# A change to a kernel

A Trainium2 kernel in Tile for eight cores. Each change is traced through the code before it is run; then its result is given, and at the end why.

## The inputs

From the reference program:

~~~python
D_MODEL = 1024
BATCH = 1
SEQ = 256
DEPTH = 1
ATT_HEADS = 8
HEAD_DIM = 64
ATT_WIDTH = ATT_HEADS * HEAD_DIM
MOBA_BLOCK = 256
MOBA_TOPK = 3
Q_CHUNK = 64
ATT_SCALE = 1.0 / math.sqrt(HEAD_DIM)
SSM_WIDTH = D_MODEL // 2
SSM_GROUP = 16
SSM_GROUPS = SSM_WIDTH // SSM_GROUP
SSM_STATE = 64
DT_MIN = 1e-3
DT_MAX = 1e-1
D_FF = 2816
N_ADA = 9
EPS = 1e-6
NEG = -1e30
IN_SPLITS = [ATT_WIDTH, 2 * ATT_WIDTH, 3 * ATT_WIDTH, 3 * ATT_WIDTH + SSM_WIDTH,
             3 * ATT_WIDTH + SSM_WIDTH + D_MODEL]
IN_COLS = 3 * ATT_WIDTH + SSM_WIDTH + 2 * D_MODEL
kernel_name = "hybrid_moba_s5_macaron_adaln"
_first_inputs = setup_float32
_narrow_inputs = setup_float32
~~~

The reference program's inputs, by name, type and shape, before any split over the cores:

~~~text
x: bfloat16 [1, 256, 1024]
c: bfloat16 [1, 1024]
w_ada: bfloat16 [1, 1024, 9216]
b_ada: bfloat16 [1, 9216]
norm_ffn1: bfloat16 [1, 1024]
w_ffn1_in: bfloat16 [1, 1024, 5632]
w_ffn1_out: bfloat16 [1, 2816, 1024]
norm_mix: bfloat16 [1, 1024]
w_in: bfloat16 [1, 1024, 4096]
lam_re: bfloat16 [1, 32, 64]
lam_im: bfloat16 [1, 32, 64]
log_dt: bfloat16 [1, 32]
ssm_b_re: bfloat16 [1, 32, 64, 16]
ssm_b_im: bfloat16 [1, 32, 64, 16]
ssm_c_re: bfloat16 [1, 32, 16, 64]
ssm_c_im: bfloat16 [1, 32, 16, 64]
ssm_d: bfloat16 [1, 512]
w_glu: bfloat16 [1, 512, 512]
b_glu: bfloat16 [1, 512]
w_br_att: bfloat16 [1, 512, 1024]
w_br_ssm: bfloat16 [1, 512, 1024]
w_out: bfloat16 [1, 1024, 1024]
norm_ffn2: bfloat16 [1, 1024]
w_ffn2_in: bfloat16 [1, 1024, 5632]
w_ffn2_out: bfloat16 [1, 2816, 1024]
norm_final: bfloat16 [1024]
~~~

## The kernel

This version passes the check below. Parts that the changes do not touch are left out, as marked.

~~~python
import contextlib
import math
import numpy as np
import concourse.bass as bass
from concourse import mybir
F32 = mybir.dt.float32
BF = mybir.dt.bfloat16
A = mybir.AluOpType
ACTF = mybir.ActivationFunctionType
X = mybir.AxisListType.X
ENG = mybir.EngineType
D = 1024
NH = 352
KD = 8
L = 4
EPS = 1e-6
NKV = 8 + 65
ALL8 = ("core_a", "core_b", "hbm")
SHARED = {"fg", "fth", "fth1", "fa1", "fu", "cm", "send", "gth", "q"}
KORD = (0, 4, 1, 5, 2, 6, 3, 7)
HID = ((0, 128), (128, 128), (256, 96))
def input_shard_spec():
# ... lines 23 to 37 left out
def _bf16(a):
    import ml_dtypes
    return np.asarray(a).astype(ml_dtypes.bfloat16)
def _own_table():
    t = np.zeros((8, 128, 9), dtype=np.float32)
    for r in range(8):
        t[r, :, r] = 1.0
        t[r, :, 8] = 2.0 ** (-(r + 1))
    return t
def _rel_table():
    p = np.arange(128)[:, None]
    k0 = np.arange(128)[None, :]
    k1 = np.arange(256)[None, :]
    ra = np.where(k0 <= p, k0 - p, -1e33)
    rb = np.where(k1 <= p + 128, k1 - (p + 128), -1e33)
    return _bf16(np.concatenate([ra, rb], axis=1).astype(np.float32))
def kernel(tc, ins, outs):
    nc = tc.nc
    PE, V, S, P, SP = nc.tensor, nc.vector, nc.scalar, nc.gpsimd, nc.sync
    out = outs[0]
    RG = [list(range(8))]
# ... lines 59 to 63 left out
    with contextlib.ExitStack() as es:
        W = es.enter_context(tc.sbuf_pool(name="w", bufs=1))
        T = es.enter_context(tc.sbuf_pool(name="tmp", bufs=3))
        psA = es.enter_context(tc.psum_pool(name="psA", bufs=3))
        psB = es.enter_context(tc.psum_pool(name="psB", bufs=2))
        psC = es.enter_context(tc.psum_pool(name="psC", bufs=2))
        psD = es.enter_context(tc.psum_pool(name="psD", bufs=1))
        cnt = [0]
        def sb(shape, dt=F32, name=None):
            cnt[0] += 1
            if name in SHARED:
                return T.tile(shape, dt, name=f"{name}_{cnt[0]}", tag=name)
            return W.tile(shape, dt, name=f"{name or 't'}_{cnt[0]}", tag=f"{name or 't'}_{cnt[0]}")
        def ps(pool, shape, dt=F32):
            cnt[0] += 1
            tag = {id(psA): "A", id(psB): "B", id(psC): "C", id(psD): "D"}[id(pool)]
            return pool.tile(shape, dt, name=f"ps{tag}_{cnt[0]}", tag=tag)
        def mm(o, l, r, start, stop):
            return PE.matmul(o, l, r, start=start, stop=stop, skip_group_check=True)
        es.enter_context(tc.manual_schedule(engines={ENG.PE, ENG.DVE, ENG.Activation, ENG.Pool, ENG.SP}))
        r0 = sb([128, 8, 2], F32, "r0")
        r1 = sb([128, 8, 3], F32, "r1")
        r2 = sb([128, 8, 4], F32, "r2")
        rE1 = [sb([128, 8, 128], BF, "rE1") for _ in range(2)]
        rE2 = [sb([128, 8, 128], BF, "rE2") for _ in range(2)]
        rE2s = [sb([128, 8, 1], F32, "rE2s") for _ in range(2)]
        rA = [sb([128, 4, 128], BF, "rA") for _ in range(2)]
# ... lines 91 to 96 left out
        rE7s = [sb([128, 8, 1], F32, "rE7s") for _ in range(2)]
        bufs = [r0, r1, r2] + rE1 + rE2 + rE2s + rA + rS + rE4 + rE5 + rE5s + rE6 + rE7 + rE7s
        c_sb = sb([128, 8], BF, "c")
        SP.dma_start(out=c_sb[:], in_=ins["c"][0].rearrange("(p k) -> p k", p=128))
        x_sb = sb([128, 2, D], BF, "x")
        for h in range(2):
            S.dma_start(out=x_sb[:, h, :], in_=ins["x"][0, h * 128:h * 128 + 128, :])
        spid = SP.partition_id()
        def wcols(w, c0, n):
            return w[0].rearrange("(k p) c -> p k c", p=128)[:, :, bass.ds(c0, n)]
        ada_src = ins["w_ada"][0].rearrange("(p k) c -> p k c", p=128)
        wad = [sb([128, 8, n], BF, "wada") for n in (256, 384, 512)]
        def load_ada(i, c0, n):
            for k in range(0, 8, 4):
                SP.dma_start(out=wad[i][:, k:k + 4, :], in_=ada_src[:, k:k + 4, bass.ds(spid * n + c0, n)])
        load_ada(0, 0, 256)
        own = sb([128, 9], F32, "own")
        def load_ffn_in(w, step):
            t = sb([128, KD, 2, NH], BF, "wfi")
            src = w[0].rearrange("(k p) (u c) -> p k u c", p=128, u=2)
            for k, n in step:
                if n == 1:
                    SP.dma_start(out=t[:, k, :, :], in_=src[:, k, :, bass.ds(spid * NH, NH)])
                else:
                    for u in range(2):
                        SP.dma_start(out=t[:, k:k + n, u, :], in_=src[:, k:k + n, u, bass.ds(spid * NH, NH)])
            return t
        def load_ffn_out(w):
            t = sb([128, 3, D], BF, "wfo")
            SP.dma_start(out=t[:, 0:2, :], in_=w[0, 0:256, :].rearrange("(k p) d -> p k d", p=128))
            SP.dma_start(out=t[0:96, 2, :], in_=w[0, 256:352, :])
            return t
        wfi1 = load_ffn_in(ins["w_ffn1_in"], [(kk, 1) for kk in KORD])
        SP.dma_start(out=own[:], in_=odram[bass.ds(spid, 1), :, :].rearrange("o p c -> p (o c)"))
        wfo1 = load_ffn_out(ins["w_ffn1_out"])
        load_ada(1, 2048, 384)
        xo_sb = sb([128, 2, 128], BF, "xo")
        SP.dma_start(out=xo_sb[:], in_=ins["x"][0].rearrange("(h p) d -> p h d", p=128)[:, :, bass.ds(spid * 128, 128)])
        win = sb([128, KD, 576], BF, "win")
        for dst, c0, n in ((64, 1536 + spid * 64, 64), (128, spid * 64, 64), (192, 512 + spid * 64, 64),
                           (256, 1024 + spid * 64, 64), (320, 2048 + spid * 128, 128), (448, 3072 + spid * 128, 128)):
            SP.dma_start(out=win[:, :, dst:dst + n], in_=wcols(ins["w_in"], c0, n))
        rel = sb([128, 384], BF, "rel")
        SP.dma_start(out=rel[:], in_=rdram[:, :])
        load_ada(2, 5120, 512)
        wglu = sb([128, 4, 512], BF, "wglu")
        for b in range(4):
            SP.dma_start(out=wglu[:, b, :], in_=ins["w_glu"][0].rearrange("(R b c) f -> b R c f", R=8, b=4)[b])
        wbra = sb([128, 4, 128], BF, "wbra")
        wbrs = sb([128, 4, 128], BF, "wbrs")
        for t, w in ((wbra, "w_br_att"), (wbrs, "w_br_ssm")):
            for b in range(4):
                SP.dma_start(out=t[:, b, :], in_=ins[w][0].rearrange("(R b c) f -> b R c f", R=8, b=4)[b])
        bglu = sb([1, 512], BF, "bglu")
        SP.dma_start(out=bglu[:], in_=ins["b_glu"][0:1, :])
        wout = sb([128, KD, 128], BF, "wout")
        SP.dma_start(out=wout[:], in_=ins["w_out"][0].rearrange("(k p) c -> p k c", p=128))
        nfb = sb([128, 128], BF, "nfb")
        SP.dma_start(out=nfb[:], in_=ins["norm_final"].rearrange("(o d) -> o d", o=1)[:, bass.ds(spid * 128, 128)].partition_broadcast(128))
        wfi2 = load_ffn_in(ins["w_ffn2_in"], ((0, 2), (2, 2), (4, 2), (6, 2)))
        wfo2 = load_ffn_out(ins["w_ffn2_out"])
        idb = sb([128, 128], BF, "idb")
        S.dma_start(out=idb[:], in_=idram[:, :])
        prm = sb([128, 6], BF, "prm")
        kv = sb([128, NKV], F32, "kv")
        tpar = sb([104, 128], BF, "tpar")
        P.dma_start(out=tpar[0:72, :], in_=ins["b_ada"][0].rearrange("(r d) -> r d", d=128))
        P.dma_start(out=tpar[72:80, :], in_=ins["norm_ffn1"][0].rearrange("(r d) -> r d", d=128))
        for g2 in range(2):
            P.dma_start(
                out=prm[64 * g2:64 * g2 + 64, 4:6],
                in_=ins["log_dt"][0:1].rearrange("o (j g) -> o g j", g=2)[:, g2, :].partition_broadcast(64),
            )
        P.dma_start(out=prm[:, 0:2], in_=ins["lam_re"][0].rearrange("(j g) p -> (g p) j", j=2))
        P.dma_start(out=prm[:, 2:4], in_=ins["lam_im"][0].rearrange("(j g) p -> (g p) j", j=2))
        P.dma_start(out=kv[:], in_=kdram[0:1, :].partition_broadcast(128))
        P.dma_start(out=tpar[96:104, :], in_=ins["norm_final"].rearrange("(r d) -> r d", d=128))
        P.dma_start(out=tpar[80:88, :], in_=ins["norm_mix"][0].rearrange("(r d) -> r d", d=128))
        P.dma_start(out=tpar[88:96, :], in_=ins["norm_ffn2"][0].rearrange("(r d) -> r d", d=128))
        b_sb = sb([128, 2, 2, 16], BF, "bsb")
        cc_sb = sb([16, 2, 2, 2, 64], BF, "ccsb")
        dcol = sb([128, 1], BF, "dcol")
        ones_b = sb([128, 512], BF, "ones_b")
        V.memset(ones_b[:], 1.0)
        dpt = ps(psD, [128, 512])
        def warm(n):
            for _ in range(n):
                mm(dpt[:], ones_b[:, 0:128], ones_b[:], True, True)
        warm(14)
        onef = sb([128, 128], F32, "onef")
        V.memset(onef[:], 1.0)
# ... lines 188 to 193 left out
        Cblk = sb([128, 2, 2, 64], BF, "Cblk")
# ... lines 195 to 197 left out
        semi = [0]
        def xch(dst, src, repeat=None, rearrange=None, sizes=None):
            sem = cc.sems[semi[0]]
            semi[0] += 1
            kw = dict(repeat=repeat) if repeat else dict(rearrange=rearrange)
            inc = cc.remote_dma_broadcast_einops(dst[:], src, remote_sem=sem, sizes=sizes, **kw)
            cc.wait_inc(sem, inc, acquire=[dst[:]])
        AG = "R p f -> S p R f"
        cth = sb([128, 8], F32, "cth")
# ... lines 207 to 220 left out
        P.tensor_tensor(rs1[:], ms1[:], half[:, 0:2], A.pow)
        def ada_part(i, nj, rbuf):
            p = ps(psC, [128, nj])
            for j in range(nj):
                for k in range(8):
                    mm(p[:, j:j + 1], wad[i][:, k, j * 128:j * 128 + 128], csl[:, k:k + 1], k == 0, k == 7)
            e = sb([128, nj], F32, "e")
            V.tensor_copy(e[:], p[:])
            xch(rbuf, e[:], repeat=AG)
# ... lines 230 to 234 left out
        P.dma_start(out=b_sb[:, 0], in_=ins["ssm_b_re"][0].rearrange("(j g) p c -> (g p) j c", j=2))
        P.dma_start(out=b_sb[:, 1], in_=ins["ssm_b_im"][0].rearrange("(j g) p c -> (g p) j c", j=2))
        P.dma_start(out=cc_sb[:, 0], in_=ins["ssm_c_re"][0].rearrange("(j g) c p -> c j g p", j=2))
        P.dma_start(out=cc_sb[:, 1], in_=ins["ssm_c_im"][0].rearrange("(j g) c p -> c j g p", j=2))
# ... lines 239 to 243 left out
        pT = sb([128, 104], F32, "pT")
# ... lines 245 to 259 left out
        MAGIC = 12582912.0
# ... lines 261 to 275 left out
        for k in KORD:
# ... lines 277 to 279 left out
            else:
                S.activation(hT[k][:], src, ACTF.Identity, scale=gs0[:, k:k + 1], bias=m0[:, k:k + 1])
        def rs_sum(recv):
            p = ps(psC, [128, 128])
            for R in range(8):
                mm(p[:], idb[:], recv[:, R, :], R == 0, R == 7)
            return p
        def send_norm(xn, gcol, rx, rsx):
            pay = sb([128, 128], BF, "pay")
            V.tensor_scalar(pay[:], xn, gcol, None, A.mult)
            xch(rx, pay[:], repeat=AG)
            sq = sb([128, 128], BF, "sq")
            S.activation(sq[:], xn, ACTF.Square)
            sp = ps(psC, [128, 1])
            mm(sp[:], sq[:], ones_b[:, 0:1], True, True)
            spay = sb([128, 1], F32, "spay")
            V.tensor_scalar(spay[:], sp[:], 1.0 / D, EPS / 8, A.mult, A.add)
            xch(rsx, spay[:], repeat=AG)
        def norm_a(rsx, std):
            ms = sb([128, 1], F32, "msr")
            V.tensor_reduce(ms[:], rsx[:, :, 0], X, A.add)
            rs = sb([128, 1], F32, "rsr")
            P.tensor_tensor(rs[:], ms[:], half[:, 0:1], A.pow)
            stdb = None
            if std:
                stdb = sb([128, 1], BF, "stdb")
                V.tensor_tensor(stdb[:], ms[:], rs[:], A.mult)
            dg = sb([128, 128], F32, "dg")
            V.tensor_scalar(dg[:], idf[:], rs[:], None, A.mult)
            return dg, stdb
        def norm_b(dgs, rbc, srow):
            dg, stdb = dgs
            bp = ps(psC, [128, 256])
            if stdb is not None:
                mm(bp[0:1, 128:256], stdb[:], idb[:], True, True)
            mm(bp[:, 0:128], onef[:], dg[:], True, True)
            if stdb is not None:
                S.copy(srow, bp[0:1, 128:256])
            S.copy(rbc, bp[:, 0:128])
        TR = sb([128, 2, 2, 2, 65], F32, "TR")
        TU = sb([128, 2, 2, 2, 65], F32, "TU")
# ... lines 321 to 323 left out
        P.tensor_scalar(TR[:, 1, 0], s65, -1.0, 0.0, A.mult, A.add)
        P.tensor_copy(TR[:, 1, 1], c65)
        P.tensor_copy(TU[:, 0, 0], c65)
        P.tensor_scalar(TU[:, 0, 1], s65, -1.0, 0.0, A.mult, A.add)
        P.tensor_copy(TU[:, 1, 0], s65)
        P.tensor_copy(TU[:, 1, 1], c65)
        ctp = ps(psC, [128, 2, 2, 16], BF)
        for ri in range(2):
            for j in range(2):
                PE.transpose(ctp[:, ri, j, :], cc_sb[:, ri, j].rearrange("c g p -> c (g p)"), idb[0:16, 0:16])
        cT = sb([128, 2, 2, 16], F32, "cT")
        V.tensor_copy(cT[:], ctp[:])
        for j in range(2):
            for g2 in range(2):
                hp = slice(64 * g2, 64 * g2 + 64)
                c0 = 16 * (2 * j + g2)
                P.tensor_copy(Cblk[hp, 0, j, c0:c0 + 16], cT[hp, 0, j])
                P.tensor_scalar(Cblk[hp, 1, j, c0:c0 + 16], cT[hp, 1, j], -1.0, 0.0, A.mult, A.add)
        gu1 = [ps(psA, [128, 2, 256]) for _ in HID]
        for k in KORD:
            for i, (o, n) in enumerate(HID):
                for u in range(2):
                    mm(gu1[i][:n, u, :], wfi1[:, k, u, o:o + n], hT[k][:], k == 0 and u == 0, k == KD - 1)
        ar = sb([128, 2, 8], F32, "ar")
        ai = sb([128, 2, 8], F32, "ai")
# ... lines 349 to 367 left out
        tm = [sb([128, 2, 16], F32, "tm") for _ in range(2)]
        fre = q3[:].unsqueeze(2).broadcast_to([128, 2, 16])
        fim = q5[:].unsqueeze(2).broadcast_to([128, 2, 16])
        V.tensor_tensor(tm[0][:], b_sb[:, 0], fre, A.mult)
# ... lines 372 to 376 left out
        def cmul(out_re, out_im, ure, uim, are, aim, neg_im):
            shp = [128, 2, 4, 16]
            ub = [u.unsqueeze(2).broadcast_to(shp) for u in (ure, uim)]
            ab = [a.unsqueeze(3).broadcast_to(shp) for a in (are, aim)]
            t = [sb(shp, F32, f"cmul{i}") for i in range(4)]
            V.tensor_tensor(t[0][:], ub[0], ab[0], A.mult)
            V.tensor_tensor(t[1][:], ub[1], ab[1], A.mult)
            V.tensor_tensor(t[2][:], ub[0], ab[1], A.mult)
            V.tensor_tensor(t[3][:], ub[1], ab[0], A.mult)
            V.tensor_tensor(out_re, t[0][:], t[1][:], A.subtract)
            if neg_im:
                V.scalar_tensor_tensor(out_im, t[2][:].rearrange("p a b c -> p (a b c)"), -1.0, t[3][:].rearrange("p a b c -> p (a b c)"), A.mult, A.subtract)
            else:
                V.tensor_tensor(out_im, t[2][:], t[3][:], A.add)
        Gc = sb([128, 2, 2, 4, 16], BF, "Gc")
        cmul(Gc[:, 0], Gc[:, 1], bb[:, 0], bb[:, 1], ar[:, :, 0:4], ai[:, :, 0:4], False)
        for j in range(2):
            for g2 in range(2):
                hp = slice(64 * g2, 64 * g2 + 64)
                c0 = 16 * (2 * j + g2)
                P.tensor_copy(Gblk[hp, :, j, 0:4, c0:c0 + 16], Gc[hp, :, j])
        d0 = sb([128, 2, 2, 33], F32, "d0")
        for ri in range(2):
            V.tensor_copy(d0[:, ri], mag[:, :, 7:8].broadcast_to([128, 2, 33]))
        V.memset(d0[:, :, :, 0:1], 0.0)
        x0T = sb([128, 256], F32, "x0T")
        x1 = [sb([128, 128], F32, "x1") for _ in range(2)]
        ada1 = sb([128, 24], F32, "ada1")
        acts = [sb([128, 3, 128], BF, "act") for _ in range(2)]
        def evac(send, yps):
            S.copy(send[:, 0:4, :], yps[0][:])
            V.tensor_copy(send[:, 4:8, :], yps[1][:])
        for h in range(2):
            hs = slice(h * 128, h * 128 + 128)
            for i, (o, n) in enumerate(HID):
                th = sb([128, 128], BF, "fth1")
                S.activation(th[:n], gu1[i][:n, 0, hs], ACTF.Silu)
                V.tensor_tensor(acts[h][:n, i, :], th[:n], gu1[i][:n, 1, hs], A.mult)
        warm(1)
        ada_part(1, 3, r1)
        for h in range(2):
            send = sb([128, 8, 128], BF, "send")
            yps = []
            for mh in range(2):
                yp = ps(psB, [128, 4, 128])
                yps.append(yp)
                for m4 in range(4):
                    m = mh * 4 + m4
                    for i, (o, n) in enumerate(HID):
                        mm(yp[:, m4, :], wfo1[:n, i, m * 128:m * 128 + 128], acts[h][:n, i, :], i == 0, i == 2)
            evac(send, yps)
            xch(rE1[h], send[:], rearrange="R p S f -> S p R f")
        dum = sb([1, 1], F32, "dum")
        S.activation(dum[:], hpi[0:1, :], ACTF.Exp)
        tp = ps(psC, [128, 256], BF)
        for h in range(2):
            PE.transpose(tp[:, h * 128:h * 128 + 128], xo_sb[:, h, :], idb[:])
        S.copy(x0T[:], tp[:])
        nown = sb([128, 3], F32, "nown")
        ntm = sb([128, 3, 8], F32, "ntm")
        ohb = own[:, 0:8].unsqueeze(1)
        V.tensor_tensor(ntm[:], pT[:, 80:104].rearrange("p (n k) -> p n k", k=8), ohb.broadcast_to([128, 3, 8]), A.mult)
        V.tensor_reduce(nown[:], ntm[:], X, A.add)
        V.tensor_tensor(ada1[:], r1[:].rearrange("p r j -> p (r j)"), pT[:, 16:40], A.add)
        a1t = sb([128, 3, 8], F32, "a1t")
        a1o = sb([128, 3], F32, "a1o")
        V.tensor_tensor(a1t[:], ada1[:].rearrange("p (v k) -> p v k", k=8), ohb.broadcast_to([128, 3, 8]), A.mult)
        sh2b = sb([128, 8], BF, "sh2b")
        V.tensor_copy(sh2b[:], ada1[:, 8:16])
        V.tensor_reduce(a1o[:], a1t[:], X, A.add)
        gt1 = sb([128, 1], F32, "gt1")
        V.tensor_scalar(gt1[:], a1o[:, 0:1], 0.5, None, A.mult)
        gsc2 = sb([128, 1], F32, "gsc2")
        V.scalar_tensor_tensor(gsc2[:], a1o[:, 2:3], 1.0, nown[:, 0:1], A.add, A.mult)
        zin = [sb([128, 4, 33], F32, "zin") for _ in range(2)]
        z = [sb([128, 4, 33], F32, "z") for _ in range(2)]
        V.memset(zin[0][:, :, 0:1], 0.0)
        rbc2 = sb([128, 256], F32, "rbc2")
        srow2 = [sb([1, 128], BF, "srow") for _ in range(2)]
        qT = [sb([64, 128], BF, "qT") for _ in range(2)]
        kT = sb([64, 256], BF, "kT")
        vt = sb([128, 2, 64], BF, "vt")
        u2 = [sb([128, 2, 32], BF, "u2") for _ in range(2)]
        gth = [sb([128, 2, 128], BF, "gthm") for _ in range(2)]
        tsg = [sb([128, 128], F32, "tsg") for _ in range(2)]
        gr = [sb([128, 2, 128], BF, "gr") for _ in range(2)]
        shr = sb([1, 256], BF, "shr")
        shc = sb([128, 3], F32, "shc")
        st = [dict(), dict()]
        def rb(h):
            return rbc2[:, h * 128:h * 128 + 128]
        def mix_x1(h):
            p = rs_sum(rE1[h])
            V.scalar_tensor_tensor(x1[h][:], p[:], gt1[:], x0T[:, h * 128:h * 128 + 128], A.mult, A.add)
            send_norm(x1[h][:], gsc2[:], rE2[h], rE2s[h])
        def shift2():
            p = ps(psB, [1, 192])
            for k in range(KD):
                mm(p[:], sh2b[:, k:k + 1], win[:, k, 64:256], k == 0, k == KD - 1)
            S.copy(shr[:, 64:256], p[:])
            S.copy(shr[:, 0:64], p[:, 0:64])
            pc = ps(psB, [128, 3])
            for j, (c0, n) in enumerate(((256, 64), (320, 128), (448, 128))):
                for k in range(KD):
                    mm(pc[:n, j:j + 1], win[:, k, c0:c0 + n], sh2b[:, k:k + 1], k == 0, k == KD - 1)
            V.tensor_copy(shc[0:64, 0:1], pc[0:64, 0:1])
            V.tensor_scalar(shc[:, 1:3], pc[:, 1:3], 0.5, None, A.mult)
        def mA(h):
            X2 = rE2[h]
            up = ps(psA, [128, 128])
            for k in range(KD):
                mm(up[:], win[:, k, 0:128], X2[:, k, :], k == 0, False)
            dgs = norm_a(rE2s[h], True)
            qk = ps(psA, [128, 128])
            st[h]["qk"] = qk
            for k in range(KD):
                mm(qk[:], win[:, k, 128:256], X2[:, k, :], k == 0, False)
            vp = ps(psC, [128, 64])
            for k in range(KD):
                mm(vp[:], X2[:, k, :], win[:, k, 256:320], k == 0, k == KD - 1)
            norm_b(dgs, rb(h), srow2[h][:])
            mm(up[:], shr[:, 0:128], srow2[h][:], False, True)
            mm(qk[:], shr[:, 128:256], srow2[h][:], False, True)
            for ip in range(2):
                hp = slice(64 * ip, 64 * ip + 64)
                V.tensor_tensor(
                    u2[h][hp],
                    up[hp].rearrange("p (m q i) -> p i q m", q=2, i=2)[:, ip],
                    rb(h)[hp].rearrange("p (m q i) -> p i q m", q=2, i=2)[:, ip],
                    A.mult,
                )
            S.copy(vt[:, h, :], vp[:])
        def mB(h):
            wp = ps(psB, [128, 4, 32])
            for ri in range(2):
                for j in range(2):
                    for q in range(2):
                        mm(wp[:, ri * 2 + j, :], WinT[:, q, ri, j, :], u2[h][:, q, :], q == 0, q == 1)
            Pm = sb([128, 2, 4, 32], F32, "Pm")
            lo = 32 * h
            V.tensor_tensor(
                Pm[:], wp[:].unsqueeze(1).broadcast_to([128, 2, 4, 32]),
                TR[:, :, :, :, 1 + lo:33 + lo].rearrange("p a r j m -> p a (r j) m"), A.mult)
            V.tensor_tensor(zin[h][:, :, 1:33].rearrange("p (a j) m -> p a j m", a=2), Pm[:, :, 0:2, :], Pm[:, :, 2:4, :], A.add)
            V.tensor_tensor_scan(
                z[h][:].rearrange("p a m -> p (a m)"), d0[:].rearrange("p r j m -> p (r j m)"),
                zin[h][:].rearrange("p a m -> p (a m)"), 0.0, A.mult, A.add)
            if h == 0:
                V.tensor_copy(zin[1][:, :, 0:1], z[0][:, :, 32:33])
            Qm = sb([128, 2, 4, 32], F32, "Qm")
            V.tensor_tensor(
                Qm[:], z[h][:, :, 0:32].unsqueeze(1).broadcast_to([128, 2, 4, 32]),
                TU[:, :, :, :, lo:32 + lo].rearrange("p a r j m -> p a (r j) m"), A.mult)
            Xs = sb([128, 2, 2, 32], BF, "Xs")
            V.tensor_tensor(Xs[:], Qm[:, :, 0:2, :], Qm[:, :, 2:4, :], A.add)
            st[h]["Xs"] = Xs
        def mC(h):
            qk = st[h]["qk"]
            gp = ps(psA, [128, 2, 128])
            for g in range(2):
                for k in range(KD):
                    mm(gp[:, g], win[:, k, 320 + 128 * g:448 + 128 * g], rE2[h][:, k, :], k == 0, k == KD - 1)
            V.scalar_tensor_tensor(qT[h][:], qk[0:64], 0.125, rb(h)[0:64], A.mult, A.mult)
            V.tensor_tensor(kT[:, h * 128:h * 128 + 128], qk[64:128], rb(h)[64:128], A.mult)
            V.tensor_tensor(gr[h][:], gp[:], rb(h).unsqueeze(1).broadcast_to([128, 2, 128]), A.mult)
        def mD(h):
            nk = 128 * (h + 1)
            Xs = st[h]["Xs"]
            sp = ps(psB, [128, 256])
            mm(sp[:, :nk], qT[h][:], kT[:, :nk], True, True)
            yp = ps(psC, [128, 2, 32])
            for qi in range(2):
                for qs in range(qi + 1):
                    mm(yp[:, qi, :], Dm[:, qi - qs, :], u2[h][:, qs, :], qs == 0, False)
                for ri in range(2):
                    for j in range(2):
                        mm(yp[:, qi, :], CAblk[:, ri, j, 2 * qi:2 * qi + 2, :].rearrange("p s c -> p (s c)"), Xs[:, ri, j, :],
                           False, ri == 1 and j == 1)
            ypf = yp[:].rearrange("p q m -> p (q m)")
            g1 = sb([128, 64], F32, "g1")
            S.activation(g1[:], ypf, ACTF.Square)
            sc = sb([128, 256], F32, "sc")
            rl = rel[:, 0:128] if h == 0 else rel[:, 128:384]
            V.scalar_tensor_tensor(sc[:, :nk], rl, own[:, 8:9], sp[:, :nk], A.mult, A.add)
            g2 = sb([128, 64], F32, "g2")
            V.tensor_scalar(g2[:], g1[:], 0.044715, 1.0, A.mult, A.add)
            nmx = sb([128, 1], F32, "nmx")
            V.tensor_reduce(nmx[:], sc[:, :nk], X, A.max, negate=True)
            g3 = sb([128, 64], F32, "g3")
            V.tensor_tensor(g3[:], g2[:], ypf, A.mult)
            g4 = sb([128, 64], F32, "g4")
            S.activation(g4[:], g3[:], ACTF.Tanh, scale=math.sqrt(2 / math.pi))
            pr = sb([128, 256], BF, "pr")
            sm = sb([128, 1], F32, "sm")
            S.activation(pr[:, :nk], sc[:, :nk], ACTF.Exp, bias=nmx[:], accum_out=sm[:])
            yg = sb([128, 64], BF, "yg")
            V.scalar_tensor_tensor(yg[:], g4[:], 1.0, ypf, A.add, A.mult)
            xch(rS[h], yg[:], repeat="R (b c) f -> S (R c) b f", sizes={"c": 16})
            V.reciprocal(sm[:], sm[:])
            pn = sb([128, 256], BF, "pn")
            V.scalar_tensor_tensor(pn[:, :nk], pr[:, :nk], sm[:], rbc2[:, :nk], A.mult, A.mult)
            st[h]["pn"] = pn
        def mE(h):
            nk = 128 * (h + 1)
            pn = st[h]["pn"]
            pt = ps(psB, [128, 256], BF)
            for kb in range(h + 1):
                PE.transpose(pt[:, kb * 128:kb * 128 + 128], pn[:, kb * 128:kb * 128 + 128], idb[:])
            pts = sb([128, 256], BF, "pts")
            V.tensor_copy(pts[:, :nk], pt[:, :nk])
            yt = ps(psC, [64, 128])
            for kb in range(h + 1):
                mm(yt[:], vt[:, kb, :], pts[:, kb * 128:kb * 128 + 128], kb == 0, kb == h)
            ya = sb([64, 128], BF, "ya")
            S.activation(ya[:], yt[:], ACTF.Identity, bias=shc[0:64, 0:1])
            xch(rA[h], ya[:], repeat="R (b c) f -> S (R c) b f", sizes={"c": 16})
            for g in range(2):
                S.activation(gth[h][:, g], gr[h][:, g], ACTF.Tanh, scale=0.5, bias=shc[:, 1 + g:2 + g])
            P.tensor_scalar(tsg[h][:], gth[h][:, 1], 1.0, 1.0, A.mult, A.add)
        bgl2 = sb([1, 4, 8, 16], BF, "bgl2")
        wglu2 = sb([128, 4, 4, 128], BF, "wglu2")
        def glu_perm(ts):
            for t in ts:
                P.tensor_copy(
                    wglu2[:, :, t, :].rearrange("p b (R c) -> p b R c", R=8),
                    wglu[:].rearrange("p b (R t c) -> p t b R c", R=8, t=4)[:, t])
        def mix_merge(h):
            rSv = rS[h][:].rearrange("p (i b) f -> p b i f", i=2)
            zt = sb([128, 4, 128], BF, "zt")
            ys = sb([128, 4, 2, 64], BF, "ys")
            for m2 in range(2):
                zp = ps(psB, [128, 2, 128])
                for mi in range(2):
                    mt = 2 * m2 + mi
                    mm(zp[:, mi, :], bgl2[:, mt].rearrange("o R c -> o (R c)"), ones_b[0:1, 0:128], True, False)
                    for b in range(4):
                        mm(zp[:, mi, :], wglu2[:, b, mt, :], rSv[:, b], False, b == 3)
                S.activation(zt[:, 2 * m2:2 * m2 + 2], zp[:], ACTF.Tanh, scale=0.25)
            ap_ = ps(psA, [128, 128])
            for b in range(4):
                mm(ap_[:], wbra[:, b, :], rA[h][:, b, :], b == 0, b == 3)
            for b in range(4):
                V.scalar_tensor_tensor(
                    ys[:, b], zt[:, b, :].rearrange("p (i f) -> p i f", i=2), 1.0, rSv[:, b], A.add, A.mult)
            sp_ = ps(psA, [128, 2, 2, 32])
            for b in range(4):
                mm(sp_[:].rearrange("p i q m -> p (i q m)"), wbrs[:, b, :], ys[:, b].rearrange("p i f -> p (i f)"), b == 0, b == 3)
            ma = sb([128, 128], F32, "ma")
            V.scalar_tensor_tensor(ma[:], gth[h][:, 0], 1.0, ap_[:], A.add, A.mult)
            msx = sb([128, 32, 2, 2], F32, "msx")
            V.tensor_tensor(
                msx[:].rearrange("p m q i -> p i q m"),
                sp_[:], tsg[h][:].rearrange("p (m q i) -> p i q m", q=2, i=2), A.mult)
            mg = sb([128, 128], BF, "mg")
            V.scalar_tensor_tensor(mg[:], ma[:], 4.0, msx[:].rearrange("p m q i -> p (m q i)"), A.mult, A.add)
            xch(rE4[h], mg[:], repeat=AG)
        x2 = [sb([128, 128], F32, "x2") for _ in range(2)]
        x2t = [sb([128, 128], F32, "x2t") for _ in range(2)]
        def mix_out(h):
            p = ps(psC, [128, 128])
            for k in range(KD):
                mm(p[:], wout[:, k, :], rE4[h][:, k, :], k == 0, k == KD - 1)
            V.scalar_tensor_tensor(x2[h][:], p[:], gt2[:], x1[h][:], A.mult, A.add)
            send_norm(x2[h][:], gsc3[:], rE5[h], rE5s[h])
        rbc3 = [sb([128, 128], F32, "rbc3") for _ in range(2)]
        shc3 = sb([128, 6], F32, "shc3")
        def shift3():
            pc = ps(psC, [128, 6])
            for i, (o, n) in enumerate(HID):
                for u in range(2):
                    for k in range(KD):
                        mm(pc[:n, 3 * u + i:3 * u + i + 1], wfi2[:, k, u, o:o + n], sh3b[:, k:k + 1], k == 0, k == KD - 1)
            for u in range(2):
                V.tensor_copy(shc3[:, 3 * u:3 * u + 2], pc[:, 3 * u:3 * u + 2])
                V.tensor_copy(shc3[0:96, 3 * u + 2:3 * u + 3], pc[0:96, 3 * u + 2:3 * u + 3])
        act2 = [sb([128, 3, 128], BF, "act2") for _ in range(2)]
        def ffn2_in(h):
            dgs = None
            gus = []
            for i, (o, n) in enumerate(HID):
                gu = ps(psA, [128, 2, 128])
                gus.append(gu)
                for u in range(2):
                    for k in range(KD):
                        mm(gu[:n, u, :], wfi2[:, k, u, o:o + n], rE5[h][:, k, :], k == 0 and u == 0, k == KD - 1)
                if i == 0:
                    dgs = norm_a(rE5s[h], False)
                if i == 1:
                    norm_b(dgs, rbc3[h][:], None)
            for i, (o, n) in enumerate(HID):
                g = sb([128, 2, 128], BF, "fg")
                V.tensor_tensor(g[:n], gus[i][:n], rbc3[h][:n].unsqueeze(1).broadcast_to([n, 2, 128]), A.mult)
                th = sb([128, 128], BF, "fth")
                S.activation(th[:n], g[:n, 0], ACTF.Silu, bias=shc3[:n, i:i + 1])
                V.scalar_tensor_tensor(act2[h][:n, i, :], g[:n, 1], shc3[:n, 3 + i:4 + i], th[:n], A.add, A.mult)
        def ffn2_out(h):
            send = sb([128, 8, 128], BF, "send")
            yps = []
            for mh in range(2):
                yp = ps(psB, [128, 4, 128])
                yps.append(yp)
                for i, (o, n) in enumerate(HID):
                    mm(yp[:].rearrange("p s f -> p (s f)"), act2[h][:n, i, :], wfo2[:n, i, mh * 512:mh * 512 + 512], i == 0, i == 2)
            evac(send, yps)
            xch(rE6[h], send[:], rearrange="R p S f -> S p R f")
        gt3b = sb([128, 128], F32, "gt3b")
        def final_send(h):
# ... lines 684 to 692 left out
            spay = sb([128, 1], F32, "spay3")
            S.activation(sq[:], x3[:], ACTF.Square, accum_out=spay[:])
            xch(rE7s[h], spay[:], repeat=AG)
        def final_out(h):
            t = sb([128, 1], F32, "ssr")
            V.tensor_reduce(t[:], rE7s[h][:, :, 0], X, A.add)
            ms = sb([128, 1], F32, "msr")
            V.tensor_scalar(ms[:], t[:], 1.0 / D, EPS, A.mult, A.add)
            rs = sb([128, 1], F32, "rsr")
            P.tensor_tensor(rs[:], ms[:], half[:, 0:1], A.pow)
            o = sb([128, 8, 128], BF, "send")
            V.tensor_scalar(o[:, 0:5], rE7[h][:, 0:5], rs[:, 0:1], None, A.mult)
            S.activation(o[:, 5:8], rE7[h][:, 5:8], ACTF.Copy, scale=rs[:, 0:1])
            SP.dma_start(out=out[0, h * 128:h * 128 + 128, :], in_=o[:].rearrange("p r f -> p (r f)"))
        warm(2)
        mix_x1(0)
        mix_x1(1)
        CAc = sb([128, 2, 2, 4, 16], BF, "CAc")
        cmul(CAc[:, 0], CAc[:, 1].rearrange("p a b c -> p (a b c)"), cT[:, 0], cT[:, 1], ar[:, :, 4:8], ai[:, :, 4:8], True)
        for j in range(2):
            for g2 in range(2):
                hp = slice(64 * g2, 64 * g2 + 64)
                c0 = 16 * (2 * j + g2)
                P.tensor_copy(CAblk[hp, :, j, :, c0:c0 + 16], CAc[hp, :, j])
        wtp = ps(psB, [128, 2, 2, 2, 128], BF)
        for q in range(2):
            for ri in range(2):
                for j in range(2):
                    PE.transpose(wtp[:, q, ri, j, :], Gblk[:, ri, j, 2 * q:2 * q + 2, :].rearrange("p s c -> p (s c)"), idb[:])
        WinT = sb([128, 2, 2, 2, 128], BF, "WinT")
        V.tensor_copy(WinT[:], wtp[:])
        dps = ps(psC, [128, 4, 64])
        for bi, s0 in enumerate((3, 2, 1, 0)):
            n = 0
            for ri in range(2):
                for j in range(2):
                    mm(dps[:, bi, :], Gblk[:, ri, j, s0:s0 + 2, :].rearrange("p s c -> p (s c)"), Cblk[:, ri, j, :], n == 0, n == 3)
                    n += 1
        Dm = sb([128, 2, 128], BF, "Dm")
        dcf = sb([128, 1], F32, "dcf")
        V.tensor_copy(dcf[:], dcol[:])
        V.scalar_tensor_tensor(Dm[:, 0, :], idf[:], dcf[:], dps[:, 0:2, :].rearrange("p a b -> p (a b)"), A.mult, A.add)
        V.tensor_copy(Dm[:, 1, :], dps[:, 2:4, :].rearrange("p a b -> p (a b)"))
        V.tensor_copy(win[:, :, 0:64], win[:, :, 64:128])
        shift2()
        mA(0)
        mB(0)
        mC(0)
        mA(1)
        mD(0)
        mB(1)
        mE(0)
        glu_perm((0, 1))
        V.tensor_scalar(bgl2[:], bglu[:].rearrange("o (R b c) -> o b R c", R=8, b=4), 2.0, None, A.mult)
        mC(1)
        mD(1)
        S.activation(dum[:], hpi[0:1, :], ACTF.Silu)
        glu_perm((2, 3))
        ada_part(2, 4, r2)
        mE(1)
        ada2 = sb([128, 32], F32, "ada2")
        V.tensor_tensor(ada2[:], r2[:].rearrange("p r j -> p (r j)"), pT[:, 40:72], A.add)
        a2t = sb([128, 4, 8], F32, "a2t")
        a2o = sb([128, 4], F32, "a2o")
        sh3b = sb([128, 8], BF, "sh3b")
        V.tensor_tensor(a2t[:], ada2[:].rearrange("p (v k) -> p v k", k=8), ohb.broadcast_to([128, 4, 8]), A.mult)
        V.tensor_copy(sh3b[:], ada2[:, 8:16])
        V.tensor_reduce(a2o[:], a2t[:], X, A.add)
        gt2 = sb([128, 1], F32, "gt2")
        V.tensor_scalar(gt2[:], a2o[:, 0:1], 0.125, None, A.mult)
        gsc3 = sb([128, 1], F32, "gsc3")
        V.scalar_tensor_tensor(gsc3[:], a2o[:, 2:3], 1.0, nown[:, 1:2], A.add, A.mult)
        dg3 = sb([128, 128], F32, "dg3")
        V.tensor_scalar(dg3[:], idf[:], a2o[:, 3:4], 0.5, A.mult, A.mult)
        mix_merge(0)
        mix_merge(1)
        shift3()
        mix_out(0)
        mix_out(1)
        gtp = ps(psC, [128, 128])
        mm(gtp[:], onef[:], dg3[:], True, True)
        S.copy(gt3b[:], gtp[:])
        ffn2_in(0)
        ffn2_in(1)
        ffn2_out(0)
        ffn2_out(1)
        for h in range(2):
            xtp = ps(psC, [128, 128])
            mm(xtp[:], x2[h][:], idf[:], True, True)
            S.copy(x2t[h][:], xtp[:])
        warm(2)
        final_send(0)
        final_send(1)
# ... lines 786 to 788 left out
~~~

## The check

Each version is built for the chip and then run in the instruction-level simulator with its race detector on. The run must end, and the outputs must be finite and agree with the reference within bounds. A version can fail by a data race, a semaphore race, a deadlock, NaN or inf, wrong values, a read of memory that it has not written, or a refusal by the build. The simulator fills memory that was never written with NaN and refuses most reads of bytes that still belong to an earlier tile. Tile gives a tile its slot at its first write; tiles of one tag take their slots in the order in which the code first writes them, while other ready work may be reordered; a deadlock over slots is found when the kernel is built.

## Change 1, to the kernel above

~~~diff
--- before.py
+++ after.py
@@ -106,10 +106,10 @@
             return w[0].rearrange("(k p) c -> p k c", p=128)[:, :, bass.ds(c0, n)]
         ada_src = ins["w_ada"][0].rearrange("(p k) c -> p k c", p=128)
         wad = [sb([128, 8, n], BF, "wada") for n in (256, 384, 512)]
-        def load_ada(i, c0, n):
-            for k in range(0, 8, 4):
-                SP.dma_start(out=wad[i][:, k:k + 4, :], in_=ada_src[:, k:k + 4, bass.ds(spid * n + c0, n)])
-        load_ada(0, 0, 256)
+        def load_ada(i, c0, n, step):
+            for k in range(0, 8, step):
+                SP.dma_start(out=wad[i][:, k:k + step, :], in_=ada_src[:, k:k + step, bass.ds(spid * n + c0, n)])
+        load_ada(0, 0, 256, 4)
         own = sb([128, 9], F32, "own")
         def load_ffn_in(w, step):
             t = sb([128, KD, 2, NH], BF, "wfi")
@@ -123,22 +123,27 @@
             return t
         def load_ffn_out(w):
             t = sb([128, 3, D], BF, "wfo")
-            SP.dma_start(out=t[:, 0:2, :], in_=w[0, 0:256, :].rearrange("(k p) d -> p k d", p=128))
+            SP.dma_start(out=t[:, 0, :], in_=w[0, 0:128, :])
+            SP.dma_start(out=t[:, 1, :], in_=w[0, 128:256, :])
             SP.dma_start(out=t[0:96, 2, :], in_=w[0, 256:352, :])
             return t
         wfi1 = load_ffn_in(ins["w_ffn1_in"], [(kk, 1) for kk in KORD])
         SP.dma_start(out=own[:], in_=odram[bass.ds(spid, 1), :, :].rearrange("o p c -> p (o c)"))
         wfo1 = load_ffn_out(ins["w_ffn1_out"])
-        load_ada(1, 2048, 384)
+        load_ada(1, 2048, 384, 2)
         xo_sb = sb([128, 2, 128], BF, "xo")
         SP.dma_start(out=xo_sb[:], in_=ins["x"][0].rearrange("(h p) d -> p h d", p=128)[:, :, bass.ds(spid * 128, 128)])
         win = sb([128, KD, 576], BF, "win")
         for dst, c0, n in ((64, 1536 + spid * 64, 64), (128, spid * 64, 64), (192, 512 + spid * 64, 64),
                            (256, 1024 + spid * 64, 64), (320, 2048 + spid * 128, 128), (448, 3072 + spid * 128, 128)):
-            SP.dma_start(out=win[:, :, dst:dst + n], in_=wcols(ins["w_in"], c0, n))
+            if n == 64:
+                SP.dma_start(out=win[:, :, dst:dst + n], in_=wcols(ins["w_in"], c0, n))
+            else:
+                for k in range(0, 8, 4):
+                    SP.dma_start(out=win[:, k:k + 4, dst:dst + n], in_=wcols(ins["w_in"], c0, n)[:, k:k + 4])
         rel = sb([128, 384], BF, "rel")
         SP.dma_start(out=rel[:], in_=rdram[:, :])
-        load_ada(2, 5120, 512)
+        load_ada(2, 5120, 512, 2)
         wglu = sb([128, 4, 512], BF, "wglu")
         for b in range(4):
             SP.dma_start(out=wglu[:, b, :], in_=ins["w_glu"][0].rearrange("(R b c) f -> b R c f", R=8, b=4)[b])
@@ -150,10 +155,11 @@
         bglu = sb([1, 512], BF, "bglu")
         SP.dma_start(out=bglu[:], in_=ins["b_glu"][0:1, :])
         wout = sb([128, KD, 128], BF, "wout")
-        SP.dma_start(out=wout[:], in_=ins["w_out"][0].rearrange("(k p) c -> p k c", p=128))
+        for k in range(0, 8, 4):
+            SP.dma_start(out=wout[:, k:k + 4], in_=ins["w_out"][0].rearrange("(k p) c -> p k c", p=128)[:, k:k + 4])
         nfb = sb([128, 128], BF, "nfb")
         SP.dma_start(out=nfb[:], in_=ins["norm_final"].rearrange("(o d) -> o d", o=1)[:, bass.ds(spid * 128, 128)].partition_broadcast(128))
-        wfi2 = load_ffn_in(ins["w_ffn2_in"], ((0, 2), (2, 2), (4, 2), (6, 2)))
+        wfi2 = load_ffn_in(ins["w_ffn2_in"], [(kk, 1) for kk in range(8)])
         wfo2 = load_ffn_out(ins["w_ffn2_out"])
         idb = sb([128, 128], BF, "idb")
         S.dma_start(out=idb[:], in_=idram[:, :])
@@ -306,9 +312,9 @@
                 V.tensor_tensor(stdb[:], ms[:], rs[:], A.mult)
             dg = sb([128, 128], F32, "dg")
             V.tensor_scalar(dg[:], idf[:], rs[:], None, A.mult)
-            return dg, stdb
+            return dg, stdb, rs
         def norm_b(dgs, rbc, srow):
-            dg, stdb = dgs
+            dg, stdb, _ = dgs
             bp = ps(psC, [128, 256])
             if stdb is not None:
                 mm(bp[0:1, 128:256], stdb[:], idb[:], True, True)
@@ -327,18 +333,6 @@
         P.tensor_scalar(TU[:, 0, 1], s65, -1.0, 0.0, A.mult, A.add)
         P.tensor_copy(TU[:, 1, 0], s65)
         P.tensor_copy(TU[:, 1, 1], c65)
-        ctp = ps(psC, [128, 2, 2, 16], BF)
-        for ri in range(2):
-            for j in range(2):
-                PE.transpose(ctp[:, ri, j, :], cc_sb[:, ri, j].rearrange("c g p -> c (g p)"), idb[0:16, 0:16])
-        cT = sb([128, 2, 2, 16], F32, "cT")
-        V.tensor_copy(cT[:], ctp[:])
-        for j in range(2):
-            for g2 in range(2):
-                hp = slice(64 * g2, 64 * g2 + 64)
-                c0 = 16 * (2 * j + g2)
-                P.tensor_copy(Cblk[hp, 0, j, c0:c0 + 16], cT[hp, 0, j])
-                P.tensor_scalar(Cblk[hp, 1, j, c0:c0 + 16], cT[hp, 1, j], -1.0, 0.0, A.mult, A.add)
         gu1 = [ps(psA, [128, 2, 256]) for _ in HID]
         for k in KORD:
             for i, (o, n) in enumerate(HID):
@@ -399,6 +393,18 @@
         for ri in range(2):
             V.tensor_copy(d0[:, ri], mag[:, :, 7:8].broadcast_to([128, 2, 33]))
         V.memset(d0[:, :, :, 0:1], 0.0)
+        ctp = ps(psC, [128, 2, 2, 16], BF)
+        for ri in range(2):
+            for j in range(2):
+                PE.transpose(ctp[:, ri, j, :], cc_sb[:, ri, j].rearrange("c g p -> c (g p)"), idb[0:16, 0:16])
+        cT = sb([128, 2, 2, 16], F32, "cT")
+        V.tensor_copy(cT[:], ctp[:])
+        for j in range(2):
+            for g2 in range(2):
+                hp = slice(64 * g2, 64 * g2 + 64)
+                c0 = 16 * (2 * j + g2)
+                P.tensor_copy(Cblk[hp, 0, j, c0:c0 + 16], cT[hp, 0, j])
+                P.tensor_scalar(Cblk[hp, 1, j, c0:c0 + 16], cT[hp, 1, j], -1.0, 0.0, A.mult, A.add)
         x0T = sb([128, 256], F32, "x0T")
         x1 = [sb([128, 128], F32, "x1") for _ in range(2)]
         ada1 = sb([128, 24], F32, "ada1")
@@ -424,6 +430,23 @@
                     m = mh * 4 + m4
                     for i, (o, n) in enumerate(HID):
                         mm(yp[:, m4, :], wfo1[:n, i, m * 128:m * 128 + 128], acts[h][:n, i, :], i == 0, i == 2)
+            if h == 1:
+                nown = sb([128, 3], F32, "nown")
+                ntm = sb([128, 3, 8], F32, "ntm")
+                ohb = own[:, 0:8].unsqueeze(1)
+                V.tensor_tensor(ntm[:], pT[:, 80:104].rearrange("p (n k) -> p n k", k=8), ohb.broadcast_to([128, 3, 8]), A.mult)
+                V.tensor_reduce(nown[:], ntm[:], X, A.add)
+                V.tensor_tensor(ada1[:], r1[:].rearrange("p r j -> p (r j)"), pT[:, 16:40], A.add)
+                a1t = sb([128, 3, 8], F32, "a1t")
+                a1o = sb([128, 3], F32, "a1o")
+                V.tensor_tensor(a1t[:], ada1[:].rearrange("p (v k) -> p v k", k=8), ohb.broadcast_to([128, 3, 8]), A.mult)
+                sh2b = sb([128, 8], BF, "sh2b")
+                V.tensor_copy(sh2b[:], ada1[:, 8:16])
+                V.tensor_reduce(a1o[:], a1t[:], X, A.add)
+                gt1 = sb([128, 1], F32, "gt1")
+                V.tensor_scalar(gt1[:], a1o[:, 0:1], 0.5, None, A.mult)
+                gsc2 = sb([128, 1], F32, "gsc2")
+                V.scalar_tensor_tensor(gsc2[:], a1o[:, 2:3], 1.0, nown[:, 0:1], A.add, A.mult)
             evac(send, yps)
             xch(rE1[h], send[:], rearrange="R p S f -> S p R f")
         dum = sb([1, 1], F32, "dum")
@@ -432,22 +455,6 @@
         for h in range(2):
             PE.transpose(tp[:, h * 128:h * 128 + 128], xo_sb[:, h, :], idb[:])
         S.copy(x0T[:], tp[:])
-        nown = sb([128, 3], F32, "nown")
-        ntm = sb([128, 3, 8], F32, "ntm")
-        ohb = own[:, 0:8].unsqueeze(1)
-        V.tensor_tensor(ntm[:], pT[:, 80:104].rearrange("p (n k) -> p n k", k=8), ohb.broadcast_to([128, 3, 8]), A.mult)
-        V.tensor_reduce(nown[:], ntm[:], X, A.add)
-        V.tensor_tensor(ada1[:], r1[:].rearrange("p r j -> p (r j)"), pT[:, 16:40], A.add)
-        a1t = sb([128, 3, 8], F32, "a1t")
-        a1o = sb([128, 3], F32, "a1o")
-        V.tensor_tensor(a1t[:], ada1[:].rearrange("p (v k) -> p v k", k=8), ohb.broadcast_to([128, 3, 8]), A.mult)
-        sh2b = sb([128, 8], BF, "sh2b")
-        V.tensor_copy(sh2b[:], ada1[:, 8:16])
-        V.tensor_reduce(a1o[:], a1t[:], X, A.add)
-        gt1 = sb([128, 1], F32, "gt1")
-        V.tensor_scalar(gt1[:], a1o[:, 0:1], 0.5, None, A.mult)
-        gsc2 = sb([128, 1], F32, "gsc2")
-        V.scalar_tensor_tensor(gsc2[:], a1o[:, 2:3], 1.0, nown[:, 0:1], A.add, A.mult)
         zin = [sb([128, 4, 33], F32, "zin") for _ in range(2)]
         z = [sb([128, 4, 33], F32, "z") for _ in range(2)]
         V.memset(zin[0][:, :, 0:1], 0.0)
@@ -481,6 +488,9 @@
                     mm(pc[:n, j:j + 1], win[:, k, c0:c0 + n], sh2b[:, k:k + 1], k == 0, k == KD - 1)
             V.tensor_copy(shc[0:64, 0:1], pc[0:64, 0:1])
             V.tensor_scalar(shc[:, 1:3], pc[:, 1:3], 0.5, None, A.mult)
+        def gate(h, g):
+            for k in range(KD):
+                mm(st[h]["gp"][:, g], win[:, k, 320 + 128 * g:448 + 128 * g], rE2[h][:, k, :], k == 0, k == KD - 1)
         def mA(h):
             X2 = rE2[h]
             up = ps(psA, [128, 128])
@@ -488,15 +498,17 @@
                 mm(up[:], win[:, k, 0:128], X2[:, k, :], k == 0, False)
             dgs = norm_a(rE2s[h], True)
             qk = ps(psA, [128, 128])
-            st[h]["qk"] = qk
             for k in range(KD):
                 mm(qk[:], win[:, k, 128:256], X2[:, k, :], k == 0, False)
             vp = ps(psC, [128, 64])
             for k in range(KD):
                 mm(vp[:], X2[:, k, :], win[:, k, 256:320], k == 0, k == KD - 1)
             norm_b(dgs, rb(h), srow2[h][:])
+            st[h]["gp"] = ps(psA, [128, 2, 128])
+            gate(h, 0)
             mm(up[:], shr[:, 0:128], srow2[h][:], False, True)
             mm(qk[:], shr[:, 128:256], srow2[h][:], False, True)
+            gate(h, 1)
             for ip in range(2):
                 hp = slice(64 * ip, 64 * ip + 64)
                 V.tensor_tensor(
@@ -505,7 +517,12 @@
                     rb(h)[hp].rearrange("p (m q i) -> p i q m", q=2, i=2)[:, ip],
                     A.mult,
                 )
-            S.copy(vt[:, h, :], vp[:])
+            V.tensor_tensor(kT[:, h * 128:h * 128 + 128], qk[64:128], rb(h)[64:128], A.mult)
+            S.activation(vt[:, h, :], vp[:], ACTF.Copy, scale=dgs[2][:])
+            rsq = sb([128, 1], F32, "rsq")
+            st[h]["rsq"] = rsq
+            S.activation(rsq[:], dgs[2][:], ACTF.Copy, scale=0.125)
+            S.copy(qT[h][:], qk[0:64])
         def mB(h):
             wp = ps(psB, [128, 4, 32])
             for ri in range(2):
@@ -531,14 +548,7 @@
             V.tensor_tensor(Xs[:], Qm[:, :, 0:2, :], Qm[:, :, 2:4, :], A.add)
             st[h]["Xs"] = Xs
         def mC(h):
-            qk = st[h]["qk"]
-            gp = ps(psA, [128, 2, 128])
-            for g in range(2):
-                for k in range(KD):
-                    mm(gp[:, g], win[:, k, 320 + 128 * g:448 + 128 * g], rE2[h][:, k, :], k == 0, k == KD - 1)
-            V.scalar_tensor_tensor(qT[h][:], qk[0:64], 0.125, rb(h)[0:64], A.mult, A.mult)
-            V.tensor_tensor(kT[:, h * 128:h * 128 + 128], qk[64:128], rb(h)[64:128], A.mult)
-            V.tensor_tensor(gr[h][:], gp[:], rb(h).unsqueeze(1).broadcast_to([128, 2, 128]), A.mult)
+            V.tensor_tensor(gr[h][:], st[h]["gp"][:], rb(h).unsqueeze(1).broadcast_to([128, 2, 128]), A.mult)
         def mD(h):
             nk = 128 * (h + 1)
             Xs = st[h]["Xs"]
@@ -557,7 +567,7 @@
             S.activation(g1[:], ypf, ACTF.Square)
             sc = sb([128, 256], F32, "sc")
             rl = rel[:, 0:128] if h == 0 else rel[:, 128:384]
-            V.scalar_tensor_tensor(sc[:, :nk], rl, own[:, 8:9], sp[:, :nk], A.mult, A.add)
+            V.scalar_tensor_tensor(sc[:, :nk], sp[:, :nk], st[h]["rsq"][:], rl, A.mult, A.add)
             g2 = sb([128, 64], F32, "g2")
             V.tensor_scalar(g2[:], g1[:], 0.044715, 1.0, A.mult, A.add)
             nmx = sb([128, 1], F32, "nmx")
@@ -574,7 +584,7 @@
             xch(rS[h], yg[:], repeat="R (b c) f -> S (R c) b f", sizes={"c": 16})
             V.reciprocal(sm[:], sm[:])
             pn = sb([128, 256], BF, "pn")
-            V.scalar_tensor_tensor(pn[:, :nk], pr[:, :nk], sm[:], rbc2[:, :nk], A.mult, A.mult)
+            V.tensor_scalar(pn[:, :nk], pr[:, :nk], sm[:], None, A.mult)
             st[h]["pn"] = pn
         def mE(h):
             nk = 128 * (h + 1)
@@ -583,7 +593,7 @@
             for kb in range(h + 1):
                 PE.transpose(pt[:, kb * 128:kb * 128 + 128], pn[:, kb * 128:kb * 128 + 128], idb[:])
             pts = sb([128, 256], BF, "pts")
-            V.tensor_copy(pts[:, :nk], pt[:, :nk])
+            S.copy(pts[:, :nk], pt[:, :nk])
             yt = ps(psC, [64, 128])
             for kb in range(h + 1):
                 mm(yt[:], vt[:, kb, :], pts[:, kb * 128:kb * 128 + 128], kb == 0, kb == h)
@@ -706,7 +716,9 @@
             SP.dma_start(out=out[0, h * 128:h * 128 + 128, :], in_=o[:].rearrange("p r f -> p (r f)"))
         warm(2)
         mix_x1(0)
+        warm(1)
         mix_x1(1)
+        warm(2)
         CAc = sb([128, 2, 2, 4, 16], BF, "CAc")
         cmul(CAc[:, 0], CAc[:, 1].rearrange("p a b c -> p (a b c)"), cT[:, 0], cT[:, 1], ar[:, :, 4:8], ai[:, :, 4:8], True)
         for j in range(2):
@@ -734,22 +746,30 @@
         V.scalar_tensor_tensor(Dm[:, 0, :], idf[:], dcf[:], dps[:, 0:2, :].rearrange("p a b -> p (a b)"), A.mult, A.add)
         V.tensor_copy(Dm[:, 1, :], dps[:, 2:4, :].rearrange("p a b -> p (a b)"))
         V.tensor_copy(win[:, :, 0:64], win[:, :, 64:128])
+        V.tensor_scalar(rel[:], rel[:], own[:, 8:9], None, A.mult)
         shift2()
         mA(0)
         mB(0)
+        warm(1)
+        mA(1)
+        warm(1)
+        mD(0)
         mC(0)
-        mA(1)
-        mD(0)
+        warm(1)
         mB(1)
+        warm(1)
         mE(0)
         glu_perm((0, 1))
         V.tensor_scalar(bgl2[:], bglu[:].rearrange("o (R b c) -> o b R c", R=8, b=4), 2.0, None, A.mult)
+        ada_part(2, 4, r2)
+        warm(2)
+        mD(1)
         mC(1)
-        mD(1)
         S.activation(dum[:], hpi[0:1, :], ACTF.Silu)
         glu_perm((2, 3))
-        ada_part(2, 4, r2)
+        warm(2)
         mE(1)
+        warm(3)
         ada2 = sb([128, 32], F32, "ada2")
         V.tensor_tensor(ada2[:], r2[:].rearrange("p r j -> p (r j)"), pT[:, 40:72], A.add)
         a2t = sb([128, 4, 8], F32, "a2t")
@@ -767,8 +787,10 @@
         mix_merge(0)
         mix_merge(1)
         shift3()
+        warm(1)
         mix_out(0)
         mix_out(1)
+        warm(3)
         gtp = ps(psC, [128, 128])
         mm(gtp[:], onef[:], dg3[:], True, True)
         S.copy(gt3b[:], gtp[:])
@@ -776,6 +798,7 @@
         ffn2_in(1)
         ffn2_out(0)
         ffn2_out(1)
+        warm(2)
         for h in range(2):
             xtp = ps(psC, [128, 128])
             mm(xtp[:], x2[h][:], idf[:], True, True)
~~~

### Trace

1. The hunks, in diff order.
- `load_ada` takes `step`: `wad[1]` and `wad[2]` load in four pieces of two k, `wad[0]` in two of four.
- `load_ffn_out`, the two 128-wide `win` pieces and `wout` are split into more SP DMAs, and `wfi2` is split differently, with the same destinations.
- `norm_a` also returns `rs`; `norm_b` unpacks three.
- `ctp`/`cT`/`Cblk` move from before the `gu1` matmuls to after `d0` (tag C).
- The `nown` … `gsc2` block moves into the send loop at `h == 1`, before `evac`.
- `gate(h, g)` is new. `mA` now allocates `gp` (tag A), runs both gates, writes `kT`, scaled `vt`, `rsq` and raw `qT`. `mC` keeps only the `gr` multiply.
- `mD` uses `rsq` and `rel`; `pn` drops `rbc2`; `mE` copies `pts` on ScalarE; `rel` is scaled in place.
- The order of `mA`…`mE` and `ada_part(2)` changes; `warm` calls are added.

2. DMA splits. `range(0, 8, 2)` gives k = 0, 2, 4, 6, each covering two: all eight. `wfo` pieces 0 and 1 are rows 0:128 and 128:256, as `(k p)` gave. The `win` pieces cover 0:4 and 4:8 at `dst` 320 and 448; `wout` likewise. `wfi2` takes the `n == 1` branch already used for `wfi1`, `[128, 2, 352]` on both sides. The same bytes arrive and no reader is renamed.

3. `norm_a` has two callers. `mA` uses `dgs[2]`, shape `[128, 1]` F32; `ffn2_in` passes its tuple straight to `norm_b`, which now unpacks three. Closed.

4. The `ctp` block. Is anything read before it? Printed readers are `CAc` (`cT`) and `dps` (`Cblk`), both after the send loop. `ctp` is read by one `V.tensor_copy` directly behind the transposes, so its C slot frees without later work.

5. The moved `ada1` block. Its writers stand earlier: `ada_part(1, 3, r1)` before the loop, `pT` and `own` before that. At h = 1, VectorE waits for `r1`, whose send precedes every wait in this block, so the peers are not held by it. `gt1`, `gsc2`, `sh2b` and `nown` are first read in `mix_x1`, `shift2` and the later `gsc3`. `a1o` and `ohb` remain visible, because a Python loop body shares the function's scope.

6. Arithmetic of attention. Before: q·0.125·rs and k·rs. Now `qT` holds raw q and `kT` is k·rs; the score row, one partition per query, is multiplied by `rsq` = 0.125·rs. The same product. `rel` is multiplied by `own[:, 8:9]`, a power of two, once before `mD`, and then added: the same sum, exact in bf16 apart from underflow, and -1e33/256 is still a large negative value. `vt` has tokens on partitions and is scaled by that token's rs, replacing the `rbc2` factor in `pn`. Values agree apart from rounding.

7. Operands. `scalar_tensor_tensor` in `mD` has one PSUM tensor, `sp`, and SBUF `rl`; the Trainium skill's limit of one PSUM tensor input on VectorE holds. `gr` reads PSUM `gp` and SBUF `rb(h)`. ScalarE `Copy` takes a `[128, 1]` scale; `qk[0:64]` to `qT` starts both at partition 0. `kT` keeps its old operands.

8. PSUM accumulation in `gp`. Each gate runs k = 0..7 with start at 0. Gate 1's start clears the bank's bits, as the Trainium skill describes for `first_mm`, but gate 0 has finished and needs no further add; its data is kept. The `up` and `qk` closings between them lie in other tiles.

9. Slots of tag A, `bufs=3`. `gu1`'s three tiles are last read by the `acts` loop, so all three are free by `mA(0)`. Written there in order: `up0`, `qk0`, `gp0`, filling all three. Readers: `up0` by the `u2[0]` multiplies, `qk0` by `kT` and `qT`, all inside `mA(0)`; `gp0` only by `V.tensor_tensor(gr[h][:], st[h]["gp"][:], ...)` in `mC(0)`.

10. The new order is `mA(0)`, `mB(0)`, `mA(1)`, `mD(0)`, `mC(0)`. In `mA(1)`, `up1` can take `up0`'s slot and `qk1` takes `qk0`'s. `gp1` is first written at `gate(1, 0)`, k = 0. The only slot that could serve it is `gp0`'s, which needs `mC(0)`'s `gr[0]`. Can `gr[0]` run before that point?

11. The engine order is set by `tc.manual_schedule(engines={ENG.PE, ENG.DVE, ...})`, naming all five engines. Taken as keeping the written order, VectorE's list after `mB(0)` is: `norm_a` of half 1 (reduce, `stdb`, `dg`), the two `u2[1]` multiplies, `kT`, `mD(0)`'s operations, then `gr[0]`. The `u2[1]` multiplies read `up1`, whose closing `mm(up[:], shr[:, 0:128], srow2[h][:], False, True)` stands on PE behind `gate(h, 0)`.
- PE `gate(1, 0)` waits for the release of `gp0`.
- The release waits for VectorE `gr[0]`.
- `gr[0]` stands behind `u2[1]`.
- `u2[1]` waits for PE's closing of `up1`, behind `gate(1, 0)`.
The cycle is closed, with no dependence on timing.

12. Does anything break it? `up1` and `qk1` cannot give up a slot, since both still await their closing matmuls. Tags B, C and D are other pools. Only moving `gr[0]` ahead of `u2[1]` on VectorE would break it; its inputs `gp0` and `rb(0)` are ready by then. The named manual schedule speaks against that, though its definition is not printed, so some doubt stays. Before the change, `mC(0)` stood ahead of `mA(1)`, so `gp0` was read before any second-half A tile was needed.

13. Remaining places. `gp1` is read by `mC(1)` before `mix_merge` writes further A tiles. `ada_part(2)` precedes `mD(1)`'s `xch`; the semaphore index follows code order alike on every core, and the number of exchanges is unchanged. `warm` writes `dpt` from PE alone, and no printed line reads it. `vp` and `bp` in tag C have their readers inside the same `mA`, so C does not join the cycle. `final_send` is left out and not touched.

14. Weighing. Values, operands, loads and exchanges close. The one fault is the tag A slot cycle in `mA(1)`, present on every schedule that keeps VectorE in written order, and it is met when slots are assigned at build. The forecast is a deadlock; the reservation is whether the scheduler may hoist `gr[0]`.

Verdict before the run: it deadlocks (chance of passing: 17 in 100).

### Result

The version deadlocked.

~~~text
concourse.bass_interp.DeadlockException: Deadlock detected!
Tile psA_224_947 (needed by I-948, InstMatmult from kernel.py::82) is waiting for a slot of tag 'A' of pool 'psA' (bufs=3); all of that tag's slots are held by psA_210_862, psA_216_907, psA_221_924.
If the tiles on a line above must be live at the same time, raise bufs= for their tag or give some of them another tag.
Core 0, ins I-949, InstMatmult from kernel.py::82 deadlocked waiting for instruction I-948, InstMatmult from kernel.py::82 to start in instruction I-949
Core 0, ins I-950, InstMatmult from kernel.py::82 deadlocked waiting for instruction I-949, InstMatmult from kernel.py::82 to start in instruction I-950
~~~

## Trying a fix

Steps 10 and 11 found this. `psA_224_947` is `gp1`; the holders `psA_210_862`, `psA_216_907` and `psA_221_924` are `gp0`, `up1` and `qk1`. The repair must put `gr[0]`, the reader of `gp0`, ahead of `mA(1)` on VectorE, so `mC(0)` moves there.

~~~diff
--- before.py
+++ after.py
@@ -751,9 +751,9 @@
         mA(0)
         mB(0)
+        mC(0)
         warm(1)
         mA(1)
         warm(1)
         mD(0)
-        mC(0)
         warm(1)
         mB(1)
~~~

`gr[0]` needs only `gp0` and `rb(0)`, both written in `mA(0)`, so all three A slots can be free for `up1`, `qk1` and `gp1`. `mC(1)` reads `gp1` before `mix_merge` writes another A tile. The patch adds no tile and no bytes. The remaining risk is a second fault hidden by the deadlock, in the moved blocks, the new attention scaling or the left-out lines; nothing printed shows one. Chance of passing: 88 in 100.

The patched version passed the check.

The run confirms that reading `gp0` before `mA(1)` ends the deadlock and that no second fault shows; the patched version was not run on a chip. It cures the fault and gives up only the change's later place for `mC(0)`. The sentence "The repair must put `gr[0]`" above is too strong: closing `up` on PE before `gate(h, 0)` would also let `up1`'s slot go (not run).

## Why change 1 failed

The deciding rule comes from the message: a tile waits until a slot of its tag is free. Written order under `tc.manual_schedule` fits the result, since a hoisted `gr[0]` would have freed the slot; its definition is not printed. Before the change `mC(0)` wrote and read its own `gp` ahead of `mA(1)`, so no gate tile was held across the next half's A tiles.

On a chip. The build stops while the instructions are being ordered, so no program exists and nothing reaches a chip.

The trace in hindsight. Steps 9 to 11 decided it, and the run of the patched version bears them out.

Three statements are false. Step 12 says "Only moving `gr[0]` ahead of `u2[1]` on VectorE would break it". Placing the closing matmul of `up` before `gate(h, 0)` on PE would also break it: `u2[1]` could then run and release `up`'s slot (not run). For the same reason step 14's "present on every schedule that keeps VectorE in written order" is too wide: PE's order must be kept too. Step 5 says that `nown` is first read after the moved block, but the line that writes `gsc2`, inside the block, reads `nown[:, 0:1]`; its writer stands before that, so nothing follows from it.

Step 11's reading of `manual_schedule` was a guess. The deadlock settles the doubt kept in steps 12 and 14: `gr[0]` was not hoisted. The trace named no second fault, and the passing run shows none.

To carry over. When a matmul group is moved earlier and its PSUM reader is left in a later stage, count the tag's live tiles at each first write. Then check whether the reader that frees the needed slot stands, on its engine, behind work that waits for that same write or for an instruction queued behind it.
